# A change to a kernel

A Trainium2 kernel in Tile. Each change is traced through the code before it is run; then its result is given, and at the end why.

## The inputs

From the reference program:

~~~python
D_MODEL = 1024
BATCH = 1
SEQ = 2048
DEPTH = 1
N_MIXERS = 2
POOL_EXPAND = 2
D_POOL = POOL_EXPAND * D_MODEL
POOL_WINDOWS = (2, 4, 8, 16)
N_POOL_GROUPS = len(POOL_WINDOWS)
POOL_GROUP = D_POOL // N_POOL_GROUPS
HEAD_DIM = 64
N_HEADS = D_MODEL // HEAD_DIM
N_KV = 4
HPG = N_HEADS // N_KV
D_ATT = N_HEADS * HEAD_DIM
D_KV = N_KV * HEAD_DIM
N_BRANCH = 3
CMP_BLOCK = 32
CMP_STRIDE = 16
CMP_HIDDEN = 4 * HEAD_DIM
SEL_BLOCK = 64
SEL_TOPN = 8
WINDOW = 256
Q_BLOCK = 64
NSA_SPLITS = (D_ATT, D_KV, D_KV, D_KV, D_KV, D_KV, D_KV, D_ATT, N_BRANCH * N_HEADS)
NSA_VALUE_SLOTS = (2, 4, 6)
D_NSA_IN = sum(NSA_SPLITS)
N_POOL_LAYERS = (DEPTH + N_MIXERS - 1) // N_MIXERS
N_NSA_LAYERS = DEPTH // N_MIXERS
DN_ALPHA = (2.0 * DEPTH) ** 0.25
DN_BETA = (8.0 * DEPTH) ** -0.25
LN_EPS = 1e-5
NEG_INF = -1e30
FORCE_SCORE = 1e9
kernel_name = 'hybrid_pool_nsa_deepnorm'
_drawn_inputs = setup_inputs
def setup_inputs(seed: int = 0) -> dict:
    key = jax.random.key(seed)
    k = jax.random.split(key, 16)
    nA, nB = N_POOL_LAYERS, N_NSA_LAYERS
    def nrm(kk, shape, scale):
        return jax.random.normal(kk, shape, jnp.float32) * scale
    pool_col = jnp.asarray(np.concatenate([np.full(D_POOL, DN_BETA), np.ones(D_POOL)]), dtype=jnp.float32)
    nsa_col = jnp.asarray(np.concatenate([np.full(n, DN_BETA if s in NSA_VALUE_SLOTS else 1.0)
                                          for s, n in enumerate(NSA_SPLITS)]), dtype=jnp.float32)
    return {
        'x': nrm(k[0], (BATCH, SEQ, D_MODEL), 1.0),
        'ln_g': 1.0 + nrm(k[1], (DEPTH, D_MODEL), 0.02),
        'ln_b': nrm(k[2], (DEPTH, D_MODEL), 0.02),
        'pool_w_in': nrm(k[3], (nA, D_MODEL, 2 * D_POOL), D_MODEL ** -0.5) * pool_col,
        'pool_w_grp': nrm(k[4], (nA, N_POOL_GROUPS, POOL_GROUP, POOL_GROUP), POOL_GROUP ** -0.5),
        'pool_scale': 1.0 + nrm(k[5], (nA, D_POOL), 0.02),
        'pool_w_out': nrm(k[6], (nA, D_POOL, D_MODEL), D_POOL ** -0.5 * DN_BETA),
        'nsa_w_in': nrm(k[7], (nB, D_MODEL, D_NSA_IN), D_MODEL ** -0.5) * nsa_col,
        'nsa_cmp_pos_k': nrm(k[8], (nB, CMP_BLOCK, HEAD_DIM), 0.02),
        'nsa_cmp_w1_k': nrm(k[9], (nB, CMP_BLOCK * HEAD_DIM, CMP_HIDDEN), (CMP_BLOCK * HEAD_DIM) ** -0.5),
        'nsa_cmp_w2_k': nrm(k[10], (nB, CMP_HIDDEN, HEAD_DIM), CMP_HIDDEN ** -0.5),
        'nsa_cmp_pos_v': nrm(k[11], (nB, CMP_BLOCK, HEAD_DIM), 0.02),
        'nsa_cmp_w1_v': nrm(k[12], (nB, CMP_BLOCK * HEAD_DIM, CMP_HIDDEN), (CMP_BLOCK * HEAD_DIM) ** -0.5),
        'nsa_cmp_w2_v': nrm(k[13], (nB, CMP_HIDDEN, HEAD_DIM), CMP_HIDDEN ** -0.5),
        'nsa_w_out': nrm(k[14], (nB, D_ATT, D_MODEL), D_ATT ** -0.5 * DN_BETA),
    }
def setup_inputs(seed=0):
    import zlib
    import numpy as np
    out = dict(_drawn_inputs(seed))
    spreads = {}
    factors = {'ln_b': 2.781, 'pool_scale': 8.0}
    for name, (base, spread) in spreads.items():
        noise = np.random.default_rng([zlib.crc32(name.encode()), seed]).standard_normal(out[name].shape)
        drawn = base * np.exp(spread * noise) if base else spread * noise
        out[name] = __import__('jax').numpy.asarray(drawn.astype(out[name].dtype))
    for name, factor in factors.items():
        out[name] = (out[name] * factor).astype(out[name].dtype)
    return out
~~~

## The kernel

This version passes the check below. Lines that stand in the diff are not repeated here, as marked.

~~~python
from contextlib import ExitStack
import concourse.bass as bass
import concourse.tile as tile
from concourse import mybir
from concourse._compat import with_exitstack
F32 = mybir.dt.float32
F32R = mybir.dt.float32r
AF = mybir.ActivationFunctionType
OP = mybir.AluOpType
P = 128
S = 2048
D = 1024
DP = 2048
NG = 4
GC = DP // NG
WINDOWS = (2, 4, 8, 16)
ALPHA = 2.0 ** 0.25
EPS = 1e-5
HS = S // 2
# ... lines 20 to 315 stand in the diff
    import concourse.bacc as bacc
# ... lines 317 to 323 stand in the diff
        "wuT": w_in[:, :DP].T,
        "wz": wz,
        "wg": np.asarray(inputs["pool_w_grp"])[0],
        "scale": np.asarray(inputs["pool_scale"])[0].reshape(NT, P).T,
        "wo": np.asarray(inputs["pool_w_out"])[0],
# ... lines 329 to 335 stand in the diff
        arrays[f"in_{name}"] = a
        args[name] = nc.dram_tensor(f"in_{name}", a.shape, mybir.dt.from_np(a.dtype), kind="ExternalInput").ap()
    out = nc.dram_tensor("out_y", _OUT, F32, kind="ExternalOutput").ap()
    with tile.TileContext(nc) as tc:
        pool_mixer_kernel(tc, **args, out=out.rearrange("b s d -> (b s) d"))
    r = run_bass_kernel_spmd(nc, [arrays], core_ids=[0])
    return r.results[0]["out_y"]
~~~

## The check

Each version is built for the chip and then run in the instruction-level simulator with its race detector on. The run must end, and the outputs must be finite and agree with the reference within bounds. A version can fail by a data race, a semaphore race, a deadlock, NaN or inf, wrong values, a read of memory that it has not written, or a refusal by the build. The simulator fills memory that was never written with NaN and refuses most reads of bytes that still belong to an earlier tile. Tile gives a tile its slot at its first write; tiles of one tag take their slots in the order in which the code first writes them, while other ready work may be reordered; a deadlock over slots is found when the kernel is built. The race detector takes semaphore waits and drains, with what follows from them, as order. Queue order serves between TensorE's matmuls and transposes, except in the row-tile case below; on another engine it does not order a compute instruction's write after an earlier compute instruction's read, whatever the distance. It also counts as data races, when nothing orders them, two engines on one PSUM bank and 32-partition quadrant, reads included; two matmuls from different row tiles of one tiling mode into one bank and quadrant; and two Pool instructions in which different Q7 cores both read or both write the same 16 partitions, the cores being counted from each operand's start partition. A wait on an engine's compute instruction covers its earlier compute instructions. Most reads of SBUF or PSUM bytes last written under another tensor's name are refused, padding included.

## Change 1, to the kernel above

~~~diff
--- before.py
+++ after.py
@@ -20,296 +20,559 @@
 KD = D // P
 KC = GC // P
 NT = DP // P
+NP = NT // 2
 MT = HS // P
 B = 512
 OFF = 16
 WARM = 19
+W2 = 5
+RAW = 3
+BUDGET = 4.2
+SCRATCH = 1024
+A_SLOT = (0, 1, 4, 3, 5, 6, 2)
+class Task:
+    def __init__(self, ready, due, cost, run):
+        self.ready, self.due, self.cost, self.run = ready, due, cost, run
 @with_exitstack
 def pool_mixer_kernel(ctx: ExitStack, tc, x, xT, wuT, wz, wg, scale, wo, ln_g, ln_b, out):
     nc = tc.nc
     const = ctx.enter_context(tc.tile_pool(name="const", bufs=1))
-    big = ctx.enter_context(tc.tile_pool(name="big", bufs=1))
-    xp = ctx.enter_context(tc.tile_pool(name="xp", bufs=KD))
-    st = ctx.enter_context(tc.tile_pool(name="st", bufs=6))
-    wk = ctx.enter_context(tc.tile_pool(name="wk", bufs=8))
+    xp = ctx.enter_context(tc.tile_pool(name="xp", bufs=KD // 2))
+    wp = ctx.enter_context(tc.tile_pool(name="wp", bufs=W2))
+    rp = ctx.enter_context(tc.tile_pool(name="rp", bufs=RAW))
+    zp = ctx.enter_context(tc.tile_pool(name="zp", bufs=2))
+    vp = ctx.enter_context(tc.tile_pool(name="vp", bufs=1))
+    np_ = ctx.enter_context(tc.tile_pool(name="np", bufs=2))
     sm = ctx.enter_context(tc.tile_pool(name="sm", bufs=4))
-    ps = ctx.enter_context(tc.tile_pool(name="ps", bufs=4, space=bass.MemoryType.PSUM))
+    ps = ctx.enter_context(tc.tile_pool(name="ps", bufs=8, space=bass.MemoryType.PSUM))
     dr = ctx.enter_context(tc.tile_pool(name="dr", bufs=1, space=bass.MemoryType.DRAM))
-    gw = [big.tile([P, KC, HS], F32, name=f"gw{g}") for g in range(NG)]
     halo = const.tile([P, NT, OFF], F32, name="halo")
     sc = const.tile([P, NT], F32, name="sc")
     inv = const.tile([P, OFF], F32, name="inv")
     mhalf = const.tile([P, 1], F32, name="mhalf")
     gain = const.tile([P, D], F32, name="gain")
     shift = const.tile([P, D], F32, name="shift")
-    wp = [dr.tile([P, KC, HS], F32, name=f"wp{g}") for g in range(NG)]
+    wv_d = [dr.tile([P, 2, KD // 2, 2 * P], F32, name=f"wv{p}") for p in range(NP)]
+    ws_d = {(k, p): [dr.tile([P, 2, 2 if i < 3 else 1, B], F32, name=f"ws{k}{p}_{i}") for i in range(4)]
+            for p in range(NP) for k in "zv"}
+    g_d = [[dr.tile([P, 7, B], F32, name=f"g{h}_{p}") for p in range(NP)] for h in range(2)]
+    wo_d = [[dr.tile([P, 2, B], F32, name=f"wo{j}_{k}") for k in range(NP)] for j in range(7)]
+    t1_d = [dr.tile([P, B], F32, name=f"t1_{k}") for k in range(NP)]
+    t2_d = [dr.tile([P, B], F32, name=f"t2_{k}") for k in range(NP)]
     def f32(ap):
         return ap.bitcast(F32)
-    def load(src):
-        raw = st.tile([P, B], F32, name="raw")
-        nc.sync.dma_start(raw[:, :src.shape[1]], src)
-        return raw
-    def split(src, hi=None, lo=None):
-        if hi is None:
-            hi = st.tile([P, B], F32R, name="hi")
-            lo = st.tile([P, B], F32R, name="lo")
-            if len(src.shape) == 3:
-                a = src.shape[1]
-                h, l = (t.rearrange("p (a b) -> p a b", a=a) for t in (hi, lo))
-            else:
-                h, l = hi, lo
-        else:
-            h, l = hi, lo
-        nc.scalar.activation(h, src, AF.Copy)
-        nc.vector.tensor_sub(l, src, f32(h))
-        return hi, lo
+    def psum():
+        return ps.tile([P, B], F32, name="acc")
+    stores = []
+    taken = {"raw": 0, "w2": 0}
+    places = {"raw": RAW, "w2": W2}
+    def take(kind):
+        for t in [t for t in stores if t[2] is not None and t[2][0] == kind and t[2][1] <= taken[kind] - places[kind]]:
+            stores.remove(t)
+            t[1]()
+        taken[kind] += 1
+    def raw_tile():
+        take("raw")
+        return rp.tile([P, 4, B], F32, name="raw")
+    def w2_tile():
+        take("w2")
+        return wp.tile([P, 2, 2, B], F32R, name="w2")
+    def split(hi, lo, src):
+        nc.scalar.activation(hi, src, AF.Copy)
+        nc.vector.tensor_sub(lo, src, f32(hi))
     def mm3(o, a, b, first, last):
         (ah, al), (bh, bl) = a, b
-        nc.tensor.matmul(o, ah, bh, start=first, stop=False)
-        nc.tensor.matmul(o, ah, bl, start=False, stop=False)
-        nc.tensor.matmul(o, al, bh, start=False, stop=last)
-    def psum():
-        return ps.tile([P, 2, B], F32, name="acc")
-    xs = {}
-    def x_piece(h, i):
-        k, b = divmod(i, 2)
-        if b == 0:
-            xs[h, k] = (xp.tile([P, HS], F32R, name="xh"), xp.tile([P, HS], F32R, name="xl"))
-        s0 = h * HS + b * B
-        raw = load(xT[k * P:(k + 1) * P, s0:s0 + B])
-        split(raw, xs[h, k][0][:, b * B:(b + 1) * B], xs[h, k][1][:, b * B:(b + 1) * B])
-    units = []
+        nc.tensor.matmul(o, ah, bh, start=first, stop=False, skip_group_check=True)
+        nc.tensor.matmul(o, ah, bl, start=False, stop=False, skip_group_check=True)
+        nc.tensor.matmul(o, al, bh, start=False, stop=last, skip_group_check=True)
+    def sums(t, a11, a21, a12, a22):
+        def one():
+            nc.vector.scalar_tensor_tensor(t[:, 0], a21, -1.0, a22, op0=OP.mult, op1=OP.subtract)
+            nc.vector.scalar_tensor_tensor(t[:, 1], t[:, 0], -1.0, a11, op0=OP.mult, op1=OP.subtract)
+        def two():
+            nc.vector.tensor_sub(t[:, 2], a11, a21)
+            nc.vector.tensor_sub(t[:, 3], a12, t[:, 1])
+        return one, two
+    steps = []
+    jobs = []
+    queue = []
+    now = [-1]
+    def step(run, reads=()):
+        steps.append((run, list(reads)))
+        return len(steps) - 1
+    class Part:
+        def __init__(self, first, last, cost, run, w2=True, ready=-1):
+            self.first, self.last, self.cost, self.run, self.w2, self.ready = first, last, cost, run, w2, ready
+    class Job:
+        def __init__(self, raws, load, parts, until=None):
+            self.raws, self.load, self.parts, self.until = raws, load, parts, until
+            self.left, self.loaded = len(parts), False
+        def done(self):
+            return self.left == 0 and (self.until is None or now[0] >= self.until)
+    def store(f, late=2, kind=None):
+        stores.append((now[0] + late, f, (kind, taken[kind] - 1) if kind else None))
+    def later(ready, due, cost, run):
+        queue.append(Task(ready, due, cost, run))
     accs = {}
-    def fold_load(g, c):
-        r = g * GC + c * P
-        return [load(wg[g, c * P:(c + 1) * P, :])] + [
-            load(wuT[r:r + P, b * B:(b + 1) * B]) for b in range(2)]
-    def fold_prep(g, c, raws):
-        return [split(r) for r in raws]
-    def fold_run(g, c, parts):
-        if c == 0:
-            accs[g] = [psum() for _ in range(4)]
-        wgp = parts[0]
-        for m in range(KD):
-            wu = parts[1 + m // 4]
-            cols = slice((m % 4) * P, (m % 4 + 1) * P)
-            mm3(accs[g][m // 2][:, m % 2, :], (wu[0][:, cols], wu[1][:, cols]), wgp, c == 0, c == KC - 1)
-    def fold_post(g, c):
-        if c == KC - 1:
-            v = gw[g].rearrange("p c (k i) -> p c k i", i=P)
-            for q in range(4):
-                for j in range(2):
-                    src = accs[g][q][:, j, :].rearrange("p (c i) -> p c i", i=P)
-                    if j == 0:
-                        nc.scalar.activation(v[:, :, 2 * q + j, :], src, AF.Copy)
+    def fold(g, c):
+        me, w = {}, {}
+        def load():
+            r = g * GC + c * P
+            me["raw"] = raw = raw_tile()
+            nc.sync.dma_start(raw[:, 2], wg[g, c * P:(c + 1) * P, :])
+            for b in range(2):
+                nc.sync.dma_start(raw[:, b], wuT[r:r + P, b * B:(b + 1) * B])
+        def part0():
+            w["g"] = t = w2_tile()
+            split(t[:, 0, 0], t[:, 1, 0], me["raw"][:, 2])
+        def part1():
+            w["u"] = t = w2_tile()
+            for b in range(2):
+                split(t[:, 0, b], t[:, 1, b], me["raw"][:, b])
+        def run():
+            if c == 0:
+                accs[g] = [psum() for _ in range(KD)]
+            for m in range(KD):
+                cols = slice((m % 4) * P, (m % 4 + 1) * P)
+                mm3(accs[g][m], (w["u"][:, 0, m // 4, cols], w["u"][:, 1, m // 4, cols]),
+                    (w["g"][:, 0, 0], w["g"][:, 1, 0]), c == 0, c == KC - 1)
+        def evict():
+            for half in range(2):
+                e = zp.tile([P, 4, B], F32, name="z")
+                for k in range(4):
+                    if k % 2 == 0:
+                        nc.scalar.activation(e[:, k], accs[g][half * 4 + k], AF.Copy)
                     else:
-                        nc.vector.tensor_copy(v[:, :, 2 * q + j, :], src)
-            nc.scalar.dma_start(wp[g], gw[g])
-        x_piece(0, g * KC + c)
+                        nc.vector.tensor_copy(e[:, k], accs[g][half * 4 + k])
+                def out_(half=half, e=e):
+                    for q in range(2):
+                        nc.sync.dma_start(wv_d[2 * g + q][:, half], e[:, :, q * 2 * P:(q + 1) * 2 * P])
+                store(out_, 1)
+        s = step(run, [evict] if c == KC - 1 else [])
+        jobs.append(Job(1, load, [Part(s, s, 1, part0), Part(s, s, 2, part1)]))
+    xh, xl = {}, {}
+    def x_job(h, k, half, first, ready):
+        me = {}
+        Q = B // 2
+        cols = slice(half * Q, (half + 1) * Q)
+        def load():
+            me["raw"] = raw_tile().rearrange("p a (b c) -> p (a b) c", b=2)
+            for a in range(2):
+                kk = k + a * KD // 2
+                src = xT[kk * P:(kk + 1) * P, h * HS:(h + 1) * HS].rearrange("p (a b) -> p a b", a=2)
+                nc.sync.dma_start(me["raw"][:, 2 * a:2 * a + 2], src[:, :, cols])
+        def p0():
+            if half == 0:
+                xh[h, k] = xp.tile([P, 7, B], F32R, name="xh")
+                xl[h, k] = xp.tile([P, 7, B], F32R, name="xl")
+            raw = me["raw"]
+            me["sums"] = sums(raw[:, 4:8], raw[:, 0], raw[:, 1], raw[:, 2], raw[:, 3])
+            me["sums"][0]()
+        def p1():
+            me["sums"][1]()
+        def part(a, b, c):
+            return lambda: split(xh[h, k][:, a:a + c, cols], xl[h, k][:, a:a + c, cols], me["raw"][:, b:b + c])
+        fs = ((1.4, p0), (1.4, p1), (2.4, lambda: (part(0, 0, 1)(), part(1, 2, 2)())), (2, part(3, 4, 4)))
+        return Job(1, load, [Part(first, first, c, f, w2=False, ready=ready) for c, f in fs])
     zs = {}
-    def up_load(h, t, kind):
+    def up(h, p, kind):
+        me, w, acc = {}, {}, {}
+        base = len(steps)
+        def load0():
+            me["raw"] = raw = raw_tile()
+            me["t"] = raw_tile()
+            src = wz[p] if kind == "z" else wv_d[p].rearrange("p a k c -> p (a k c)")
+            nc.sync.dma_start(raw.rearrange("p a b -> p (a b)"), src)
+        def blocks():
+            r = me["raw"].rearrange("p a b -> p (a b)").rearrange("p (h k c i) -> p h k c i", h=2, k=4, c=2)
+            t = me["t"].rearrange("p a (k i) -> p a k i", i=P)
+            return r, t
+        def spill(i):
+            t, d = w[i], ws_d[kind, p][i]
+            store(lambda: nc.sync.dma_start(d, f32(t if i < 3 else t[:, :, 0:1])), kind="w2")
+        def view(i, part, n):
+            return w[i][:, part, 0:n].rearrange("p a (k i) -> p (a k) i", i=P)
+        def p0():
+            w[0] = w2_tile()
+            r = me["raw"].rearrange("p a b -> p (a b)").rearrange("p (k c i) -> p k c i", c=2, i=P)
+            split(view(0, 0, 2), view(0, 1, 2), r[:, :, 0, :])
+            spill(0)
+        def p1():
+            r, t = blocks()
+            nc.vector.tensor_sub(t[:, 1], r[:, 0, :, 0, :], r[:, 0, :, 1, :])
+            nc.vector.tensor_add(t[:, 0], r[:, 1, :, 1, :], t[:, 1])
+        def p2():
+            w[1] = w2_tile()
+            split(w[1][:, 0], w[1][:, 1], me["t"][:, 0:2])
+            spill(1)
+        def p3():
+            r, t = blocks()
+            nc.vector.tensor_sub(t[:, 2], r[:, 1, :, 1, :], r[:, 0, :, 1, :])
+            nc.vector.tensor_sub(t[:, 3], r[:, 1, :, 0, :], t[:, 0])
+        def p4():
+            w[2] = w2_tile()
+            split(w[2][:, 0], w[2][:, 1], me["t"][:, 2:4])
+            spill(2)
+        def p5():
+            w[3] = w2_tile()
+            r, t = blocks()
+            split(view(3, 0, 1), view(3, 1, 1), r[:, 1, :, 1, :])
+            spill(3)
+        used = ((base, base + 1), (base + 2, base + 3), (base + 4, base + 6), (base + 5, base + 5))
+        if h == 0:
+            jobs.append(Job(2, load0, [Part(*used[0], 2, p0), Part(*used[1], 2, p1, w2=False), Part(*used[1], 2, p2),
+                                       Part(*used[2], 2, p3, w2=False), Part(*used[2], 2, p4), Part(*used[3], 1, p5)]))
+        else:
+            def fetch(i):
+                def f():
+                    w[i] = w2_tile()
+                    nc.sync.dma_start(f32(w[i] if i < 3 else w[i][:, :, 0:1]), ws_d[kind, p][i])
+                return f
+            jobs.append(Job(0, None, [Part(*used[i], 0, fetch(i)) for i in range(4)]))
+        where = ((0, 0), (0, 1), (1, 0), (1, 1), (2, 0), (3, 0), (2, 1))
+        banks = "YZYWYWY"
+        def dest(c, half):
+            if kind == "z":
+                return me["c"][:, c, half * B:(half + 1) * B]
+            return me["c"][:, c, OFF + half * B:OFF + (half + 1) * B]
+        def product(j):
+            def run():
+                b = banks[j]
+                new = b not in acc
+                if new:
+                    acc[b] = psum()
+                i, n = where[j]
+                for k in range(4):
+                    cols = slice(k * P, (k + 1) * P)
+                    mm3(acc[b], (w[i][:, 0, n, cols], w[i][:, 1, n, cols]),
+                        (xh[h, k][:, A_SLOT[j]], xl[h, k][:, A_SLOT[j]]), new and k == 0, k == 3)
+            return run
+        def copy(o, a, func=AF.Copy):
+            return lambda: nc.scalar.activation(o(), a(), func)
+        def add(o, a):
+            return lambda: nc.vector.tensor_add(o(), o(), a())
+        def open_():
+            if kind == "z":
+                zs[p] = me["c"] = zp.tile([P, 2, HS], F32, name="z")
+            else:
+                me["c"] = vp.tile([P, 2, OFF + HS], F32, name="v")
+                if h == 0:
+                    nc.gpsimd.memset(me["c"][:, :, :OFF], 0.0)
+                else:
+                    nc.gpsimd.tensor_copy(me["c"][:, :, :OFF], halo[:, 2 * p:2 * p + 2, :])
+        fin = AF.Silu if kind == "z" else AF.Copy
+        reads = [
+            [open_, copy(lambda: dest(0, 0), lambda: acc["Y"])],
+            [add(lambda: dest(0, 0), lambda: acc["Z"])],
+            [copy(lambda: dest(1, 0), lambda: acc["Y"])],
+            [copy(lambda: dest(1, 1), lambda: acc["W"])],
+            [copy(lambda: dest(0, 1), lambda: acc["Y"]), add(lambda: dest(1, 1), lambda: dest(0, 1))],
+            [add(lambda: dest(1, 0), lambda: acc["W"])],
+            [copy(lambda: dest(0, 1), lambda: acc["Y"], fin)],
+        ]
         if kind == "z":
-            return [load(wz[t, :, b * B:(b + 1) * B]) for b in range(2)]
-        g, c = divmod(t, KC)
+            reads[2].append(copy(lambda: dest(0, 0), lambda: dest(0, 0), fin))
+            reads[6].append(lambda: nc.scalar.activation(me["c"][:, 1], me["c"][:, 1], fin))
+        for j in range(7):
+            step(product(j), reads[j])
+        if kind == "z":
+            return
+        end = base + 6
+        g = p // 2
+        win = WINDOWS[g]
+        state = {}
+        def add_shift(c, d):
+            def f():
+                v = me["c"][:, c]
+                s = state.get(c, v)
+                lo = OFF - (win - 2 * d)
+                n = np_.tile([P, OFF + HS], F32, name="n")
+                nc.vector.tensor_add(n[:, lo:], s[:, lo:], s[:, lo - d:OFF + HS - d])
+                state[c] = n
+            return f
+        def mean(c):
+            def f():
+                s, v = state[c], me["c"][:, c]
+                if h == 0:
+                    nc.vector.scalar_tensor_tensor(s[:, OFF:OFF + win - 1], s[:, OFF:OFF + win - 1], float(win),
+                                                   inv[:, :win - 1], op0=OP.mult, op1=OP.mult)
+                nc.vector.scalar_tensor_tensor(s[:, OFF:], s[:, OFF:], 1.0 / win, v[:, OFF:],
+                                               op0=OP.mult, op1=OP.subtract)
+            return f
+        def gate(c):
+            def f():
+                t = 2 * p + c
+                z = zs[p][:, c]
+                nc.vector.scalar_tensor_tensor(z, state[c][:, OFF:], sc[:, t:t + 1], z, op0=OP.mult, op1=OP.mult)
+            return f
+        due = end + 13
         if h == 0:
-            return [gw[g][:, c, b * B:(b + 1) * B] for b in range(2)]
-        return [load(wp[g][:, c, b * B:(b + 1) * B]) for b in range(2)]
-    def up_prep(h, t, kind, raws):
-        return [split(r) for r in raws]
-    def up_run(h, t, kind, parts):
-        accs[h, t, kind] = acc = psum()
-        for k in range(KD):
-            wh, wl = (w[:, (k % 4) * P:(k % 4 + 1) * P] for w in parts[k // 4])
-            xh, xl = xs[h, k]
-            cols = [slice(b * B, (b + 1) * B) for b in range(2)]
-            for b in range(2):
-                nc.tensor.matmul(acc[:, b, :], wh, xh[:, cols[b]], start=k == 0, stop=False)
-                nc.tensor.matmul(acc[:, b, :], wh, xl[:, cols[b]], start=False, stop=False)
-            for b in range(2):
-                nc.tensor.matmul(acc[:, b, :], wl, xh[:, cols[b]], start=False, stop=k == KD - 1)
-    def up_post(h, t, kind):
-        acc = accs.pop((h, t, kind)).rearrange("p a b -> p (a b)")
-        if kind == "z":
-            zs[t] = wk.tile([P, OFF + HS], F32, name="wk")
-            nc.scalar.activation(zs[t][:, :HS], acc, AF.Silu)
-            return
-        g, c = divmod(t, KC)
-        w = WINDOWS[g]
-        v = wk.tile([P, OFF + HS], F32, name="wk")
-        if h == 0:
-            nc.gpsimd.memset(v[:, :OFF], 0.0)
-        else:
-            nc.gpsimd.tensor_copy(v[:, :OFF], halo[:, t, :])
-        nc.scalar.activation(v[:, OFF:], acc, AF.Copy)
-        if h == 0:
-            nc.gpsimd.tensor_copy(halo[:, t, :], v[:, HS:])
-        s, d = v, 1
-        while d < w:
-            lo = OFF - (w - 2 * d)
-            n = wk.tile([P, OFF + HS], F32, name="wk")
-            nc.vector.tensor_add(n[:, lo:], s[:, lo:], s[:, lo - d:OFF + HS - d])
-            s, d = n, 2 * d
-        if h == 0:
-            nc.vector.scalar_tensor_tensor(s[:, OFF:OFF + w - 1], s[:, OFF:OFF + w - 1], float(w),
-                                           inv[:, :w - 1], op0=OP.mult, op1=OP.mult)
-        nc.vector.scalar_tensor_tensor(s[:, OFF:], s[:, OFF:], 1.0 / w, v[:, OFF:], op0=OP.mult, op1=OP.subtract)
-        nc.vector.scalar_tensor_tensor(gw[g][:, c, :], s[:, OFF:], sc[:, t:t + 1], zs.pop(t)[:, :HS],
-                                       op0=OP.mult, op1=OP.mult)
-    rs, stats = {}, {}
-    def down_load(h, n, k):
-        return load(wo[k * P:(k + 1) * P, n * B:(n + 1) * B])
-    def down_prep(h, n, k, raw):
-        g, c = divmod(k, KC)
-        return [split(raw)] + [split(gw[g][:, c, b * B:(b + 1) * B]) for b in range(2)]
-    def down_run(h, n, k, parts):
-        if k == 0:
-            accs[h, n] = [psum() for _ in range(MT // 2)]
-        for m in range(MT):
-            gp = parts[1 + m // 4]
-            cols = slice((m % 4) * P, (m % 4 + 1) * P)
-            mm3(accs[h, n][m // 2][:, m % 2, :], (gp[0][:, cols], gp[1][:, cols]), parts[0], k == 0, k == NT - 1)
-    later = []
-    def residual(h, m, c0, c1, acc, slot, slots=2, via_act=False):
-        if slot == 0:
-            rs[m] = wk.tile([P, OFF + HS], F32, name="wk")
-            stats[m] = sm.tile([P, slots, 6], F32, name="stats", bufs=MT)
-        row = h * HS + m * P
-        r = rs[m][:, c0:c1]
-        def fetch():
-            return load(x[row:row + P, c0:c1])[:, :c1 - c0]
-        def rest(xr):
-            if xr is not None:
-                nc.vector.scalar_tensor_tensor(r, xr, ALPHA, r, op0=OP.mult, op1=OP.add)
-            nc.vector.bn_stats(stats[m][:, slot, :], r)
-        if via_act:
-            nc.scalar.activation(r, acc, AF.Copy)
-        else:
-            nc.vector.scalar_tensor_tensor(r, fetch(), ALPHA, acc, op0=OP.mult, op1=OP.add)
-        return [fetch if via_act else lambda: None, rest]
-    def norm(h, m, pieces=1):
-        mv = sm.tile([P, 2], F32, name="mv")
-        rstd = sm.tile([P, 1], F32, name="rstd")
-        nc.vector.bn_aggr(mv, stats[m].rearrange("p a b -> p (a b)"))
-        nc.vector.tensor_scalar_add(rstd, mv[:, 1:2], EPS)
-        nc.gpsimd.tensor_tensor(rstd, rstd, mhalf, op=OP.pow)
-        r = rs.pop(m)
-        row = h * HS + m * P
-        eng = nc.sync if h == 1 else nc.gpsimd
-        for i in range(pieces):
-            cols = slice(i * D // pieces, (i + 1) * D // pieces)
-            nc.vector.scalar_tensor_tensor(r[:, cols], r[:, cols], mv[:, 0:1], gain[:, cols],
-                                           op0=OP.subtract, op1=OP.mult)
-            nc.vector.scalar_tensor_tensor(r[:, cols], r[:, cols], rstd, shift[:, cols], op0=OP.mult, op1=OP.add)
-            eng.dma_start(out[row:row + P, cols], r[:, cols])
-    def down_post(h, n, k):
-        if h == 0 and n == 0:
-            x_piece(1, k)
-        if h == 1 and n == 0:
-            wo_piece(k)
-        if k == NT - 1:
-            for m in range(MT):
-                later.append(residual(h, m, n * B, (n + 1) * B, accs[h, n][m // 2][:, m % 2, :], n, 3 if h == 1 and m == MT - 1 else 2,
-                                      via_act=m % 2 == 1))
-            if n == 1:
-                later.extend([lambda: None, lambda _, m=m: norm(h, m)] for m in range(MT))
-    wos = {}
-    def wo_piece(k):
-        if k % 2 == 0:
-            wos[k // 2] = (xp.tile([P, HS], F32R, name="xh"), xp.tile([P, HS], F32R, name="xl"))
-        cols = slice((k % 2) * B, (k % 2 + 1) * B)
-        hi, lo = wos[k // 2]
-        split(load(wo[k * P:(k + 1) * P, B:]), hi[:, cols], lo[:, cols])
-    def last_prep(m, g):
-        return split(gw[g][:, :, m * P:(m + 1) * P])
-    held = []
-    def last_run(m, g, part):
-        if g == 0:
-            accs[m, 0], accs[m, 1] = psum(), None
-        final = m == MT - 1
-        if not final:
-            last_mm(m, g, part, 0, B)
-            return
-        held.append(part)
-        if g == NG - 1:
-            finish(m - 1)
-            accs[m, 1] = psum()
-            for b in range(2):
-                for gg in range(NG):
-                    last_mm(m, gg, held[gg], b * B // 2, (b + 1) * B // 2, b)
-                if b == 0:
-                    later.append(residual(1, m, B, B + B // 2, accs[m, 0][:, 0, :B // 2], 1, 3))
-                    flush(len(later))
-    def last_mm(m, g, part, c0, c1, b=0):
-        for c in range(KC):
-            k = g * KC + c
-            cols = slice(c * P, (c + 1) * P)
-            o = (k % 2) * B
-            hi, lo = wos[k // 2]
-            mm3(accs[m, b][:, 0, :c1 - c0], (part[0][:, cols], part[1][:, cols]),
-                (hi[:, o + c0:o + c1], lo[:, o + c0:o + c1]), k == 0, k == NT - 1)
-    def finish(m):
-        residual(1, m, B, D, accs[m, 0][:, 0, :], 1)[1](None)
-        norm(1, m)
-    def last_post(m, g):
-        if g < NG - 1:
-            return
-        if m < MT - 2:
-            finish(m)
-        elif m == MT - 1:
-            residual(1, m, B + B // 2, D, accs[m, 1][:, 0, :B // 2], 2)[1](None)
-            norm(1, m, 4)
-    fetched = []
-    def flush(count):
-        for _ in range(min(count, len(later))):
-            if not fetched:
-                fetched.append(later[0][0]())
-            run = later.pop(0)[1]
-            if later:
-                fetched.append(later[0][0]())
-            run(fetched.pop(0))
-    nothing = lambda *a: None
+            later(end, due, 0, lambda: nc.gpsimd.tensor_copy(halo[:, 2 * p:2 * p + 2, :], me["c"][:, :, HS:]))
+        for c in range(2):
+            d = 1
+            while d < win:
+                later(end, due, 2, add_shift(c, d))
+                d *= 2
+            later(end, due, 2, mean(c))
+            later(end, due, 2, gate(c))
+        def sum_(i):
+            def f():
+                z = zs[p]
+                t = me["c"].rearrange("p a b -> p (a b)")[:, :4 * B].rearrange("p (a b) -> p a b", a=4)
+                if i == 0:
+                    me["sums"] = sums(t, z[:, 0, :B], z[:, 0, B:], z[:, 1, :B], z[:, 1, B:])
+                me["sums"][i]()
+                if i == 1:
+                    def out_():
+                        nc.sync.dma_start(g_d[h][p][:, 0], z[:, 0, :B])
+                        nc.sync.dma_start(g_d[h][p][:, 1:3], z[:, 1].rearrange("p (a b) -> p a b", a=2))
+                        nc.sync.dma_start(g_d[h][p][:, 3:7], t)
+                    store(out_, 1)
+            return f
+        later(end, due, 2, sum_(0))
+        later(end, due, 2, sum_(1))
+    rows, stats, held = {}, {}, {}
+    def down(h):
+        Y, Z = [], []
+        xr = {}
+        def operands(j, k, s, own=None):
+            me = {}
+            w = {}
+            even, odd = (wo[(2 * k + a) * P:(2 * k + a + 1) * P, :] for a in range(2))
+            def load():
+                me["raw"] = raw = raw_tile()
+                nc.sync.dma_start(raw[:, 0], g_d[h][k][:, A_SLOT[j]])
+                if h == 1:
+                    return
+                one, two = slice(0, B), slice(B, D)
+                first = (even[:, one], odd[:, one], odd[:, two], t1_d[k], odd[:, two], odd[:, two], odd[:, one])[j]
+                nc.sync.dma_start(raw[:, 1], first)
+                if j == 2:
+                    nc.sync.dma_start(raw[:, 2:4], even.rearrange("p (a b) -> p a b", a=2))
+                elif j == 4:
+                    nc.sync.dma_start(raw[:, 2], even[:, two])
+                elif j == 6:
+                    nc.sync.dma_start(raw[:, 2], t2_d[k])
+            def sum_():
+                raw = me["raw"]
+                if j == 2:
+                    nc.vector.tensor_sub(raw[:, 2], raw[:, 2], raw[:, 3])
+                    nc.vector.tensor_add(raw[:, 1], raw[:, 1], raw[:, 2])
+                    store(lambda: (nc.sync.dma_start(t1_d[k], raw[:, 2]), nc.sync.dma_start(t2_d[k], raw[:, 1])), 0)
+                else:
+                    nc.vector.tensor_sub(raw[:, 1], raw[:, 1], raw[:, 2])
+            def part():
+                if own is None:
+                    t = w2_tile()
+                    w["t"] = (t[:, 0], t[:, 1])
+                else:
+                    t = own()
+                    w["t"] = (t[:, 0:2], t[:, 2:4])
+                hi, lo = w["t"]
+                if h == 0:
+                    split(hi, lo, me["raw"][:, 0:2])
+                    store(lambda: nc.sync.dma_start(wo_d[j][k], f32(t[:, :, 1])), 1, "w2")
+                else:
+                    if own is None:
+                        nc.sync.dma_start(f32(t[:, :, 1]), wo_d[j][k])
+                    else:
+                        nc.sync.dma_start(f32(hi[:, 1]), wo_d[j][k][:, 0])
+                        nc.sync.dma_start(f32(lo[:, 1]), wo_d[j][k][:, 1])
+                    split(hi[:, 0], lo[:, 0], me["raw"][:, 0])
+            parts = []
+            if h == 0 and j in (2, 4, 6):
+                parts.append(Part(s, s, 2 if j == 2 else 1, sum_, w2=False))
+            parts.append(Part(s, s, 2 if h == 0 else 1, part, w2=own is None))
+            jobs.append(Job(1, load, parts))
+            return w
+        def residual(j, until):
+            half, n = {0: (0, 0), 2: (0, 1), 3: (1, 1), 6: (1, 0)}[j]
+            def f():
+                xr[j] = t = raw_tile()
+                r0 = h * HS + half * B
+                nc.sync.dma_start(t, x[r0:r0 + B, n * B:(n + 1) * B].rearrange("(m p) c -> p m c", p=P))
+            return Job(1, f, [], until)
+        def row(half, m):
+            if (h, half, m) not in rows:
+                if half == 0:
+                    if m % 2 == 0:
+                        held["z"] = zp.tile([P, 2, HS], F32, name="z")
+                    rows[h, half, m] = held["z"][:, m % 2]
+                elif m < 2:
+                    if m == 0:
+                        held["v"] = vp.tile([P, 2, OFF + HS], F32, name="v")
+                    rows[h, half, m] = held["v"][:, m, :HS]
+                else:
+                    rows[h, half, m] = np_.tile([P, OFF + HS], F32, name="n")[:, :HS]
+                stats[h, half, m] = sm.tile([P, 2, 6], F32, name="stats", bufs=8)
+            return rows[h, half, m]
+        def read(j, ms=range(4)):
+            half, n = ((0, 0), (0, 0), (0, 1), (1, 1), (1, 1), (0, 1), (1, 0))[j]
+            bank = (Y, Z, Y, Z, Y, Z, Y)[j]
+            def f():
+                for m in ms:
+                    r = row(half, m)[:, n * B:(n + 1) * B]
+                    if j in xr:
+                        nc.vector.scalar_tensor_tensor(r, xr[j][:, m], ALPHA, bank[m], op0=OP.mult, op1=OP.add)
+                    else:
+                        nc.vector.tensor_add(r, r, bank[m])
+                    if j in (1, 4, 5, 6):
+                        nc.vector.bn_stats(stats[h, half, m][:, n, :], r)
+            return f
+        def norm(half, m, pieces=1):
+            def f():
+                mv = sm.tile([P, 2], F32, name="mv")
+                rstd = sm.tile([P, 1], F32, name="rstd")
+                nc.vector.bn_aggr(mv, stats[h, half, m].rearrange("p a b -> p (a b)"))
+                nc.vector.tensor_scalar_add(rstd, mv[:, 1:2], EPS)
+                nc.gpsimd.tensor_tensor(rstd, rstd, mhalf, op=OP.pow)
+                r = rows[h, half, m]
+                r0 = h * HS + half * B + m * P
+                for i in range(pieces):
+                    cols = slice(i * D // pieces, (i + 1) * D // pieces)
+                    nc.vector.scalar_tensor_tensor(r[:, cols], r[:, cols], mv[:, 0:1], gain[:, cols],
+                                                   op0=OP.subtract, op1=OP.mult)
+                    nc.vector.scalar_tensor_tensor(r[:, cols], r[:, cols], rstd, shift[:, cols],
+                                                   op0=OP.mult, op1=OP.add)
+                    if pieces > 1:
+                        nc.sync.dma_start(out[r0:r0 + P, cols], r[:, cols])
+                if pieces == 1:
+                    store(lambda: nc.sync.dma_start(out[r0:r0 + P, :], r), 1)
+            return f
+        def spare(i):
+            def f():
+                return (xp.tile([P, 7, B], F32R, name="xh") if i % 2 == 0 else xp.tile([P, 7, B], F32R, name="xl"))
+            return f
+        for j in range(7):
+            new = j < 2
+            bank = (Y, Z, Y, Z, Y, Z, Y)[j]
+            start = j in (0, 1, 3)
+            by_rows = h == 1 and j == 6
+            ops = [None] * NP
+            base = len(steps)
+            for k in range(NP):
+                if k == NP - 2 and j in (0, 2, 3, 6):
+                    jobs.append(residual(j, base + (3 if by_rows else NP - 1)))
+                ops[k] = operands(j, k, base if by_rows else base + k, spare(k) if by_rows else None)
+            def mm(k, m, ops=ops, bank=bank, start=start):
+                hi, lo = ops[k]["t"]
+                cols = slice(m * P, (m + 1) * P)
+                mm3(bank[m], (hi[:, 0, cols], lo[:, 0, cols]), (hi[:, 1], lo[:, 1]), start and k == 0, k == NP - 1)
+            def run(k, new=new, bank=bank, mm=mm):
+                def f():
+                    if new and k == 0:
+                        bank.extend(psum() for _ in range(4))
+                    for m in range(4):
+                        mm(k, m)
+                return f
+            if by_rows:
+                for m in range(4):
+                    def run_row(m=m, mm=mm):
+                        for k in range(NP):
+                            mm(k, m)
+                    last = m == 3
+                    step(run_row, [read(j, [m])] + [norm(1, m, 4 if last else 1)])
+            else:
+                for k in range(NP):
+                    step(run(k), [read(j)] if k == NP - 1 else [])
+            end = len(steps) - 1
+            if j == 5:
+                for m in range(4):
+                    later(end, end + 9, 6, norm(0, m))
+            if j == 6 and not by_rows:
+                for m in range(4):
+                    later(end, end + 10, 6, norm(1, m))
     for g in range(NG):
         for c in range(KC):
-            units.append((fold_load, fold_prep, fold_run, fold_post, (g, c)))
+            fold(g, c)
+            i = g * KC + c
+            if i % 2 == 0:
+                jobs.append(x_job(0, i // 4, i // 2 % 2, NG * KC, -1))
     for h in range(2):
-        for t in range(NT):
+        for p in range(NP):
             for kind in "zv":
-                units.append((up_load, up_prep, up_run, up_post, (h, t, kind)))
-        for n in range(2 - h):
-            for k in range(NT):
-                units.append((down_load, down_prep, down_run, down_post, (h, n, k)))
-    for m in range(MT):
-        for g in range(NG):
-            units.append((nothing, lambda m, g, raw: last_prep(m, g), last_run, last_post, (m, g)))
+                up(h, p, kind)
+        n, free = len(jobs), len(steps) - 1
+        down(h)
+        if h == 0:
+            for i in range(8):
+                jobs.insert(n + 5 + 7 * i, x_job(1, i // 2, i % 2, len(steps), free))
     def constants():
         nc.gpsimd.iota(inv, pattern=[[1, OFF]], base=1, channel_multiplier=0, allow_small_or_imprecise_dtypes=True)
         nc.vector.reciprocal(inv, inv)
         nc.vector.memset(mhalf, -0.5)
-        nc.gpsimd.dma_start(sc, scale)
+        nc.sync.dma_start(sc, scale)
+        nc.sync.dma_start(gain, ln_g.to_broadcast([P, D]))
+        nc.sync.dma_start(shift, ln_b.to_broadcast([P, D]))
     warm = const.tile([P, 2 * P], mybir.dt.bfloat16, name="warm")
     nc.vector.memset(warm, 0.0)
     acc = psum()
     for i in range(WARM):
-        nc.tensor.matmul(acc[:, 0, :2 * P], warm[:, :P], warm, start=True, stop=True)
-    raws, parts = {}, {}
-    n = len(units)
-    for i in range(-2, n):
-        if i + 2 < n:
-            u = units[i + 2]
-            raws[i + 2] = u[0](*u[4])
-        if 0 <= i + 1 < n:
-            u = units[i + 1]
-            parts[i + 1] = u[1](*u[4], raws.pop(i + 1))
-        if i >= 0:
-            u = units[i]
-            u[2](*u[4], parts.pop(i))
-            flush(1)
-            u[3](*u[4])
-        if i == 1:
+        nc.tensor.matmul(acc[:, :2 * P], warm[:, :P], warm, start=True, stop=True)
+    parts = [(j, q) for j in jobs for q in j.parts]
+    owners = [j for j in jobs for _ in range(j.raws)]
+    users = [q for j, q in parts if q.w2]
+    need = len(steps)
+    for j, q in reversed(parts):
+        q.need = need = min(need, q.first)
+    at = {"load": 0, "part": 0}
+    def load():
+        while at["load"] < len(jobs):
+            j = jobs[at["load"]]
+            if not all(o.done() for o in owners[:max(0, taken["raw"] + j.raws - RAW)]):
+                return
+            if j.load is not None:
+                j.load()
+            j.loaded = True
+            at["load"] += 1
+    def next_part():
+        if at["part"] == len(parts):
+            return None
+        j, q = parts[at["part"]]
+        old = taken["w2"] - W2
+        if not j.loaded or q.ready > now[0] or (q.w2 and old >= 0 and users[old].last > now[0]):
+            return None
+        return q
+    def run_part():
+        j, q = parts[at["part"]]
+        q.run()
+        j.left -= 1
+        at["part"] += 1
+        load()
+        return q.cost
+    load()
+    while (q := next_part()) and q.need <= 1:
+        run_part()
+    for s, (run, reads) in enumerate(steps):
+        now[0] = s
+        run()
+        for f in reads:
+            f()
+        if s == 1:
             constants()
-        if i == NG * KC:
-            nc.sync.dma_start(gain, ln_g.to_broadcast([P, D]))
-            nc.sync.dma_start(shift, ln_b.to_broadcast([P, D]))
+        for t in [t for t in stores if t[0] <= s]:
+            stores.remove(t)
+            t[1]()
+        load()
+        budget = BUDGET * (2 if s < NG * KC or s >= len(steps) - 4 else 1)
+        while True:
+            q = next_part()
+            tasks = sorted((t for t in queue if t.ready <= s), key=lambda t: t.due)
+            t = tasks[0] if tasks else None
+            must_q = q is not None and q.need <= s + 1
+            if not must_q and (t is None or t.due > s + 1) and budget <= 0:
+                break
+            if q is not None and (must_q or t is None or q.need - 4 <= t.due - 8):
+                budget -= run_part()
+            elif t is not None:
+                queue.remove(t)
+                t.run()
+                budget -= t.cost
+            else:
+                break
+    for t in stores:
+        t[1]()
+    assert not queue and at["part"] == len(parts) and at["load"] == len(jobs)
 _OUT = (1, S, D)
 def kernel(**inputs):
     import numpy as np
@@ -317,7 +580,7 @@
     from concourse.bass_utils import run_bass_kernel_spmd
     x = np.asarray(inputs["x"])[0]
     w_in = np.asarray(inputs["pool_w_in"])[0]
-    wz = w_in[:, DP:].reshape(KD, P, NT, P).transpose(2, 1, 0, 3).reshape(NT, P, KD * P)
+    wz = w_in[:, DP:].reshape(KD, P, NP, 2 * P).transpose(2, 1, 0, 3).reshape(NP, P, KD * 2 * P)
     host = {
         "x": x,
         "xT": x.T,
@@ -329,7 +592,7 @@
         "ln_g": np.asarray(inputs["ln_g"])[0:1],
         "ln_b": np.asarray(inputs["ln_b"])[0:1],
     }
-    nc = bacc.Bacc("TRN2", target_bir_lowering=False, num_devices=1)
+    nc = bacc.Bacc("TRN2", target_bir_lowering=False, num_devices=1, dynamic_dma_scratch_size=SCRATCH)
     arrays, args = {}, {}
     for name, a in host.items():
         a = np.ascontiguousarray(a)
~~~

### Trace

**Step 1. The hunks.**
- Constants: `NP`=8, `W2`=5, `RAW`=3, `BUDGET`, `A_SLOT`, class `Task`.
- Pools: `xp` 4 (tags xh, xl), `wp` 5, `rp` 3, `zp` 2, `vp` 1, `np` 2. PSUM goes to 8 one-bank tiles. New DRAM tiles are `wv_d`, `ws_d`, `g_d`, `wo_d`, `t1_d`, `t2_d`.
- Products become seven-product block products (`sums`, `up`, `down`). Partial sums stay in a PSUM bank while it is read.
- Emission is driven by `jobs`, `parts`, `queue` and `stores`.
- Host: `wz` is regrouped by pairs, and the DMA scratch is 1024.

**Step 2. Space.** In bytes per partition:
- xp 4·2·14336 = 114688, wp 5·8192 = 40960, rp 24576, zp 16384, vp 8320, np 8320. Together 213248.
- const: 1024+64+64+4+4096+4096+512 = 9860, giving 223108. sm: 8·48+4·8+4·4 = 432, giving 223540.
- Limit: 229376−1024 = 228352, which leaves 4812. Padding the small tiles adds under 2 KiB, so it fits.
- PSUM is 8·2 KiB, exactly the eight banks. The small scratch does not starve Pool, since every DMA is now on `nc.sync`.

**Step 3. Is the algebra of `up` right?**
- `sums` gives t0=−(a21+a22), t1=S2, t2=S3, t3=S4. Slots 0..6 hold A11, A12, A22, −S1, S2, S3, S4, so `A_SLOT` orders A11, A12, S2, −S1, S3, S4, A22.
- Weights: w0=(B11,B21), w1=(T2,−T1), w2=(T3,−T4), w3=B22.
- Products: P1, P2, P6, P5, P7, P3, −P4.
- Y runs P1, U2, U3, U6; Z is P2; W is P5, then P5+P3. The reads give dest(0,0)=P1+P2, dest(1,0)=U2+P5+P3, dest(1,1)=U3+P5 and dest(0,1)=U6, which are the right four blocks.
- `new and k == 0` sets the start flag once per bank. Later matmuls add, as the Trainium skill's PSUM page describes for set bits, and it allows a synchronised mid-group read.

**Step 4. Is the algebra of `down` right?** j=2 forms raw2=B11−B12=−T1 and raw1=B22−T1=T2. j=3 loads `t1_d`=−T1 against −S1. j=4 is B22−B12, and j=6 is B21−T2=−T4. This agrees with step 3.

**Step 5. Can the late store of a fold tile block the next z tile?** The evict at step 15 stores with t[0]=16, and that store is emitted after the reads of step 16, where `open_` takes a third z. The store depends only on e and on no later tile. Ready work may be reordered, so there is no cycle here.

**Step 6. Are `wv_d` bytes written before they are read?** Group 0 is stored at step 4, group 3 at step 16. The loads of pairs 6 and 7 belong to jobs far behind, held back by three raw slots. Store precedes load.

**Step 7. The same question for `g_d[0][7]`.** The only writer is `out_`, queued by `sum_(1)` with `store(out_, 1)`. The reader is `nc.sync.dma_start(raw[:, 0], g_d[h][k][:, A_SLOT[j]])`.

Steps: the folds take 0..15 and the ups of half 0 take 16..127 (8 pairs · 14). `down(0)` begins at 128, so j=0, k=7 is step 135. For p=7, end=127 and `due = end + 13` = 140, so nothing forces its tasks before step 139. They become ready only at 127. With win=16 they cost 2·(4·2+2+2)+4 = 28, and `sum_(1)` comes last.

A middle pair for comparison: p=6 has end 113 and due 126, so its sum runs by 125 and its store by 126. The load for k=6 comes later, so that pair closes.

**Step 8. When is the load for k=7 emitted?** The job order after the insertion at n+5 is ops0..4, x0, ops5, residual, ops6, ops7. Each takes one raw. `owners[:taken + 1 - 3]` for ops7 ends at ops5, so the load goes out as soon as ops5's part is done, because `run_part` calls `load()`. The residual and ops6 loads before it need only ops4 and x0 done.

Part against task is decided by `q.need - 4 <= t.due - 8`, which means need ≤ 136 against p=7's tasks. ops3, ops4, x0 and ops5 need 131, 132, 133 and 133, so an available part always goes before a p=7 task.

By hand, if ops0..2 are done:
- s=127: ops3 (its w2 predecessor ends at 127), ops4, x0's first part. Budget 4.2−2−2−1.4 < 0.
- s=128: x0's remaining parts, 1.4+2.4+2, spend the budget.
- s=129: the ops5 part (its w2 predecessor ops0 ended at 128), then `load()` emits ops7's read of `g_d[0][7]`. ops6 follows, and only then the zero-cost halo copy and one `add_shift`.

**Step 9. Could another pace save it?** If ops4 was already done or the parts ran faster, the load moves earlier, to 128. If they ran slower, ops5 is still forced at s=132 by `must_q`. A safe order needs `sum_(1)` run by s=131 and flushed by 132. Steps 127..131 hold at most three cost-2 tasks each, 30 in all, and the x0 parts and ops5 take theirs first. So 28 units of tasks cannot be finished. If the load were held back past 134 instead, `ops[7]["t"]` would be missing at step 135. No printed line ties the load to the store.

**Step 10. What the read meets.** In code order the DMA read of `g_d[0][7]` comes before any write of that DRAM tile. Tile derives the dependency from the trace, so the later store becomes a write after this read and no read-after-write wait is made. The bytes read are unwritten.

**Step 11. Remaining places.** `t1_d` stores are flushed one step after `sum_`, while the j=3 loads are about eight jobs later, so the writer comes first. For half 1, p=7 has the same due of end+13, so `g_d[1][7]` is exposed likewise. The float32 bitcast DMAs into F32R tiles are not cast; whether the builder objects to them as matmul operands is not stated by the Trainium skill.

**Step 12. Weighing.** The algebra and the space hold. The early load of `g_d[0][7]` is fixed by the Python emission order, so it is the same on every schedule. It is expected to be met first as a read of memory never written. NaN in the output is the form it would take if the read itself were let through.

Verdict before the run: it reads memory that it has not written, or goes out of bounds (chance of passing: 6 in 100).

### Result

The version produced NaN or inf.

~~~text
NonfiniteError: g0_7_169 has 65536 nan elements, 100%
~~~

## Trying a fix

Steps 7 to 10 found it: `g0_7` is `g_d[0][7]`, and 65536 is the 128 by 512 block read for j=0. Without a link from load to store, `g_d[1][0]` to `g_d[1][2]` are also read early, from step 183. Repair: gate and earlier due.

~~~diff
--- before.py
+++ after.py
@@ -97,4 +97,6 @@
     jobs = []
     queue = []
+    gates = {}
+    written = set()
     now = [-1]
     def step(run, reads=()):
@@ -306,5 +308,5 @@
                 nc.vector.scalar_tensor_tensor(z, state[c][:, OFF:], sc[:, t:t + 1], z, op0=OP.mult, op1=OP.mult)
             return f
-        due = end + 13
+        due = end + (6 if p == NP - 1 else 13)
         if h == 0:
             later(end, due, 0, lambda: nc.gpsimd.tensor_copy(halo[:, 2 * p:2 * p + 2, :], me["c"][:, :, HS:]))
@@ -328,4 +330,5 @@
                         nc.sync.dma_start(g_d[h][p][:, 1:3], z[:, 1].rearrange("p (a b) -> p a b", a=2))
                         nc.sync.dma_start(g_d[h][p][:, 3:7], t)
+                        written.add((h, p))
                     store(out_, 1)
             return f
@@ -385,4 +388,5 @@
             parts.append(Part(s, s, 2 if h == 0 else 1, part, w2=own is None))
             jobs.append(Job(1, load, parts))
+            gates[jobs[-1]] = (h, k)
             return w
         def residual(j, until):
@@ -520,4 +524,6 @@
         while at["load"] < len(jobs):
             j = jobs[at["load"]]
+            if j in gates and gates[j] not in written:
+                return
             if not all(o.done() for o in owners[:max(0, taken["raw"] + j.raws - RAW)]):
                 return
~~~

The gate puts every `g_d` read after its stores in code order. Due 133 forces `sum_(1)` by step 132, so the store and load come at 133 and the part by 134, before step 135. In half 1 the same holds at 300, 301 and 302 for step 303. No space is added. The remaining risk is a fault that the NaN hid in `down` or half 1, a race or wrong values, or a slot cycle that the patch itself makes. Chance of passing: 68 in 100.

The patched version passed the check.

The run confirms the gate and the earlier due together; neither was run alone, nor was half 1's early read, and the patched version was not run on a chip. The patch cures the fault: each `g_d` load is now emitted after its store. It gives up the early loads of half 1's first three operands and puts the last pair's tasks ahead of operand parts that are not yet forced. The `t1_d` and `t2_d` loads still rest on job distance.

## Why change 1 failed

Tile derives order from the code order: a read emitted before the write gets no wait for it, and the later store becomes a write after a read. The gate in `load()` counted raw slots only, and the raw slots say nothing of whether the store has been emitted. That rule is Tile's; the NaN fill is the simulator's.

A chip would be harmed: it would multiply whatever that DRAM held. The earlier kernel kept `gw` in SBUF and wrote it in `up_post` before `down_prep` read it.

The trace in hindsight. The forecast named the right cause, though the run reported it as NaN and not as a read of unwritten memory. Steps 7 to 9 decided it. Recounted, one case is wrong: step 9's load at 128 cannot happen, since ops3's part waits until 127 for its w2 predecessor and the budget then puts ops5 at 129 at the earliest. Step 8 starts from a guess, "if ops0..2 are done", and step 9 covers other paces; the message names the tensor but not the step. Step 6's "Store precedes load" was not traced to emission.

Step 11's second exposure, `g_d[1][7]`, was not run by itself, and the step missed `g_d[1][0]` to `g_d[1][2]`, whose loads the half-1 ups do not hold back because they take no raw slot. The patched version gates them all. The patch touches none of the products and pools of steps 2 to 4, and the patched version passed.

To carry over. When a change makes loads and stores leave from a work queue with budgets and due steps, check for each tile, DRAM scratch included, that the writes of the bytes are emitted before the read of them, taking the last producer and its latest due step, and also any later pass whose jobs take no slot and so hold no load back.
